# A change to a kernel

A Trainium2 kernel in raw Bass. Each change is traced through the code before it is run; then its result is given, and at the end why.

## The inputs

From the reference program:

~~~python
D_MODEL = 1024
BATCH = 1
SEQ = 1024
DEPTH = 1
HEAD_DIM = 64
N_Q_HEADS = 8
N_KV_HEADS = 2
Q_PER_KV = N_Q_HEADS // N_KV_HEADS
ATTN_WIDTH = N_Q_HEADS * HEAD_DIM
KV_WIDTH = N_KV_HEADS * HEAD_DIM
WINDOW = 128
BLOCK = 128
N_BUCKETS = 32
MAX_DISTANCE = 128
CONV_WIDTH = D_MODEL - ATTN_WIDTH
CONV_GROUPS = 8
CONV_K = 3
IN_PROJ_WIDTH = ATTN_WIDTH + 2 * KV_WIDTH + 3 * CONV_WIDTH
D_FF = -(-8 * D_MODEL // (3 * 256)) * 256
N_MOD = 6
EPS = 1e-6
NEG_INF = -1e30
kernel_name = "hymba_swa_sink_shortconv_adaln_block"
_drawn_inputs = setup_inputs
def setup_inputs(seed: int = 0) -> dict:
    key = jax.random.key(seed)
    ks = jax.random.split(key, 20)
    f32 = jnp.float32
    n = lambda k, shape, scale: (jax.random.normal(k, shape, f32) * scale)
    return {
        "x": n(ks[0], (BATCH, SEQ, D_MODEL), 1.0),
        "c": n(ks[1], (BATCH, D_MODEL), 1.0),
        "rel_bias": n(ks[2], (N_BUCKETS, N_Q_HEADS), 0.5),
        "w_ada": n(ks[3], (DEPTH, D_MODEL, N_MOD * D_MODEL), D_MODEL ** -0.5),
        "b_ada": n(ks[4], (DEPTH, N_MOD * D_MODEL), 0.01),
        "g_norm1": 1.0 + n(ks[5], (DEPTH, D_MODEL), 0.02),
        "w_in": n(ks[6], (DEPTH, D_MODEL, IN_PROJ_WIDTH), D_MODEL ** -0.5),
        "sinks": n(ks[7], (DEPTH, N_Q_HEADS), 1.0),
        "conv_w": n(ks[8], (DEPTH, CONV_K, CONV_WIDTH), CONV_K ** -0.5),
        "g_attn_out": 1.0 + n(ks[9], (DEPTH, ATTN_WIDTH), 0.02),
        "g_conv_out": 1.0 + n(ks[10], (DEPTH, CONV_WIDTH), 0.02),
        "w_out": n(ks[11], (DEPTH, D_MODEL, D_MODEL), D_MODEL ** -0.5),
        "g_norm2": 1.0 + n(ks[12], (DEPTH, D_MODEL), 0.02),
        "w_gu": n(ks[13], (DEPTH, D_MODEL, 2 * D_FF), D_MODEL ** -0.5),
        "w_down": n(ks[14], (DEPTH, D_FF, D_MODEL), D_FF ** -0.5),
        "g_final": 1.0 + n(ks[15], (D_MODEL,), 0.02),
    }
def setup_inputs(seed=0):
    import zlib
    import numpy as np
    out = dict(_drawn_inputs(seed))
    spreads = {}
    factors = {'b_ada': 3.245,
     'g_norm1': 3.761,
     'sinks': 29.827,
     'g_attn_out': 69.672,
     'g_conv_out': 68.246,
     'g_norm2': 14.32,
     'g_final': 21.585}
    for name, (base, spread) in spreads.items():
        noise = np.random.default_rng([zlib.crc32(name.encode()), seed]).standard_normal(out[name].shape)
        drawn = base * np.exp(spread * noise) if base else spread * noise
        out[name] = __import__('jax').numpy.asarray(drawn.astype(out[name].dtype))
    for name, factor in factors.items():
        out[name] = (out[name] * factor).astype(out[name].dtype)
    return out
~~~

## The kernel

This version passes the check below. Parts that the changes do not touch are left out, as marked.

~~~python
from contextlib import ExitStack
import concourse.bass as bass
from concourse import mybir
P = 128
SEQ = 1024
D = 1024
HEAD = 64
HQ = 8
HKV = 2
G = HQ // HKV
ATTN = HQ * HEAD
KVW = HKV * HEAD
CONV = D - ATTN
TAPS = 3
WIDTH_IN = ATTN + 2 * KVW + 3 * CONV
FF = 2816
BUCKETS = 32
WINDOW = 128
MAX_DISTANCE = 128
EPS = 1e-6
MASKED = -1e30
KC = D // P
NT = SEQ // P
HALF = 512
QC = ATTN // P
CC = CONV // P
NQKV = QC + 2
FIRST_LOWS = 2
GROUPS = KC // 2
SLOTS = 3
FG = FF // (2 * P)
DIAGS = 2 * WINDOW + P
V_COND, V_GN1, V_GAIN, V_TAPS = 0, KC, 2 * KC, 3 * KC
V_ROWS = V_TAPS + TAPS * CC
F32 = mybir.dt.float32
F32R = mybir.dt.float32r
I32 = mybir.dt.int32
ALU = mybir.AluOpType
ACT = mybir.ActivationFunctionType
AX = mybir.AxisListType
CONV_ORDER = list(range(QC, KC))
ATTN_ORDER = list(range(QC))
WO_ORDER = CONV_ORDER + ATTN_ORDER
WO_PLACE = [2, 3, 4, 5, 6, 7, 1, 0]
WO_EARLY = 3
WO_AT = {k: WO_PLACE[n] for n, k in enumerate(WO_ORDER)}
WO_BUF = [0, 0, 0, 1, 0, 2, 1, 0]
def hymba_layer(nc, x, c, rel_bias, w_ada, b_ada, g_norm1, w_in, sinks, conv_w, g_attn_out,
                g_conv_out, w_out, g_norm2, w_gu, w_down, g_final, bucket_table, out):
    ctx = ExitStack()
    with ctx:
        def sb(name, shape, dt=F32, stack=ctx):
            return stack.enter_context(nc.sbuf_tensor(name, shape, dt))
        def sem(name):
            return ctx.enter_context(nc.semaphore(name))
# ... lines 56 to 58 left out
        res = sb("res", [P, NT, KC, P])
        rows = sb("rows", [P, 4, D])
        ident = sb("ident", [P, P])
        ones = sb("ones", [P, P])
        vrow = sb("vrow", [V_ROWS, P])
        vcol = sb("vcol", [P, V_ROWS])
        cond = sb("cond", [P, KC])
        mod1 = sb("mod1", [P, 2 * KC])
# ... lines 67 to 85 left out
            bias = sb("bias", [P, HQ, 2 * P], F32, fa)
# ... lines 87 to 91 left out
        ada1_acc = cbuf[:, :, :].rearrange("p a n -> p (a n)")
# ... lines 93 to 97 left out
            xT = sb("xT", [P, KC, SEQ], F32, fs)
# ... lines 99 to 105 left out
        with ExitStack() as fc:
# ... lines 107 to 109 left out
            raw11 = sb("raw11", [P, KC, P], F32, fc)
            gu1 = sb("gu1", [P, 2, 2, KC, P], F32R, fc)
            wd = sb("wd", [P, 2, 2, D], F32R, fc)
            act = sb("act", [P, 2, 2, SEQ], F32R, fc)
            hid = sb("hid", [P, 2, HALF], F32, fc)
            wd_raw0 = sb("wd_raw0", [P, D], F32, fc)
            raw01 = sb("raw01", [P, KC, P], F32, fc)
            wd_raw1 = sb("wd_raw1", [P, D], F32, fc)
        gu_raw = [[raw00, raw01], [raw10, raw11]]
        gu = [gu0, gu1]
        wd_raw = [wd_raw0, wd_raw1]
        ps = ctx.enter_context(nc.psum_tensor("ps", [P, 8, HALF], F32))
        ps_scores = ps[:, 2:4, :].rearrange("p b (g k) -> p (b g) k", g=2)
        ps_pT = ps[:, 4:6, :].rearrange("p b (g c q) -> p (b g) c q", g=2, c=2)
        ps_pv = ps[:, 6, 0:G * HEAD].rearrange("p (g d) -> p g d", g=G)
        ps_col = ps[:, 6, 256:256 + CC * NT].rearrange("p (i t) -> p i t", i=CC)
        ps_turn = ps[:, 7, :].rearrange("p (c q) -> p c q", c=QC)
        diag_dram = nc.dram_tensor("diag_dram", (HQ, P, DIAGS), F32, kind="Internal").ap()
        names = """vec_loaded bias_row_loaded table_loaded gn2_loaded
            ident_made const_made vec_turned vec_copied cond_made x_summed x_scaled x_turned x_copied
            ada1_init ada1_added mod_summed mod_made
            h_full h_hi h_lo h_lo_done wi_lo_first
            wi_loaded wi_hi wi_lo proj_done proj_copied xc_used b_used
            ada3_init ada3_init_row ada3_added ada3_summed ada3_made
            ada2_init ada2_init_row ada2_added ada2_summed ada2_made ada2_rows_set
# ... lines 135 to 143 left out
        S = {n: sem(n) for n in names}
# ... lines 145 to 161 left out
        def wi_loads(n):
            if n < QC:
                return [(wi_raw[:, :, u * HEAD:(u + 1) * HEAD],
                         w_in_v[:, :, (u * QC + n) * HEAD:(u * QC + n + 1) * HEAD]) for u in range(HKV)]
            return [(wi_raw[:, k:k + KC // 2, :], w_in_v[:, k:k + KC // 2, n * P:(n + 1) * P]) for k in (0, KC // 2)]
        def triple_loads(i, j):
            first = ATTN + 2 * KVW + (CONV, 2 * CONV, 0)[j]
            return [(wi_raw[:, k:k + KC // 2, :],
                     w_in_v[:, k:k + KC // 2, first:first + CONV][:, :, bass.ds(i * P, P)]) for k in (0, KC // 2)]
        block = ctx.enter_context(nc.Block())
        @block.sync
        def _(sp):
# ... lines 174 to 179 left out
            sp.wait_ge(S["ada1_init"], 1)
            sp.dma_start(ada1_acc[0:1, :], b_ada[0:2 * D].rearrange("(a n) -> a n", a=1)).then_inc(S["bias_row_loaded"], 16)
            def wait_split(n):
                if isinstance(n, int) and n <= FIRST_LOWS:
                    sp.wait_ge(S["wi_lo_first"], n)
                else:
                    sp.wait_ge(S["wi_lo"], n - FIRST_LOWS)
            def load_wi(n, loads):
                if not (isinstance(n, int) and n == 0):
                    wait_split(n)
                for dst, src in loads:
                    sp.dma_start(dst, src).then_inc(S["wi_loaded"], 16)
            def load_ada1(g):
                for part in range(2):
                    for m in range(2):
                        sp.dma_start(ada1_raw[:, part, g, :, m, :],
                                     w_ada.rearrange("(a k p) n -> a p k n", a=2, p=P)[part][:, :, m * D + g * 2 * P:m * D + (g + 1) * 2 * P]).then_inc(
                            ada1_loaded[part][g], 16)
            load_wi(0, wi_loads(0))
            load_ada1(0)
            for t in range(NT):
                sp.dma_start(res[:, t, :, :].rearrange("p k n -> p (k n)"), x_t[t]).then_inc(x_loaded[t], 16)
            load_wi(1, wi_loads(1))
            load_ada1(1)
# ... lines 204 to 230 left out
            def ada3_load(i, k):
                if k >= 2:
                    sp.wait_ge(S["ada3_added"], KC * i + k - 1)
                sp.dma_start(ADA3_RAW[k % 2], w_ada[k * P:(k + 1) * P, bass.ds((i + 3) * D, D)].rearrange(
                    "p (t n) -> p t n", t=NT if k % 2 == 0 else 2)).then_inc(ada3_loaded[k % 2], 16)
# ... lines 236 to 263 left out
            for t in range(NT):
# ... lines 265 to 267 left out
                else:
                    sp.wait_ge(S["stg_lo"], t - 1)
                sp.dma_start(res[:, t, :, :].rearrange("p k n -> p (k n)"), x_t[t]).then_inc(x_loaded[t], 16)
            sp.wait_ge(S["wo_hi"], KC)
            sp.wait_ge(S["wo_lo"], KC - WO_EARLY)
            sp.dma_start(rows[:, 0, :], g_final.rearrange("(a n) -> a n", a=1).broadcast_to([P, D])).then_inc(S["gf_loaded"], 16)
            def load_gu(g, slot):
                for m in range(2):
                    sp.dma_start(gu_raw[slot][m][:],
                                 w_gu_v[:, m][:, :, bass.ds(g * 2 * P + slot * P, P)]).then_inc(gu_loaded[slot], 16)
            def load_wd(g):
                for cch in range(2):
                    sp.dma_start(wd_raw[cch][:], w_down[bass.ds((2 * g + cch) * P, P), :]).then_inc(wd_loaded[cch], 16)
# ... lines 281 to 291 left out
            for t in range(NT):
                if t < NT - 1:
                    sp.wait_ge(S["y_made"], t + 1)
                else:
                    sp.wait_ge(S["y_made_v"], 1)
                sp.dma_start(out_t[t], res[:, t, :, :].rearrange("p k n -> p (k n)")).then_inc(S["stored"], 16)
            sp.wait_ge(S["stored"], 16 * NT)
        @block.gpsimd
        def _(pool):
            pool.memset(ident[:], 0.0)
            pool.memset(ones[:], 1.0).then_inc(S["const_made"], 1)
            pool.drain()
            pool.affine_select(out=ident[:], in_=ident[:], compare_op=ALU.not_equal, fill=1.0, base=0,
                               pattern=[[-1, P]], channel_multiplier=1).then_inc(S["ident_made"], 1)
            for n in range(FIRST_LOWS):
                pool.wait_ge(S["wi_hi"], n + 1)
                pool.tensor_tensor(wi[:, n, 1, :, :], wi_raw[:], wi[:, n, 0, :, :], ALU.subtract).then_inc(S["wi_lo_first"], 1)
            for k in range(KC):
                pool.wait_ge(S["h_full"], k + 1)
                pool.tensor_tensor(h[:, 1, k, :], xT[:, k, :], h[:, 0, k, :], ALU.subtract).then_inc(S["h_lo"], 1)
            def stage_q(b, after):
                if after is not None:
                    pool.wait_ge(S["scores_done"], after)
                w = P if isinstance(b, int) and b == 0 else 2 * P
                pool.tensor_copy(ks[:, 2 * P - w:2 * P], qkv[:, QC, bass.ds((b + 1) * P - w, w)])
                pool.tensor_copy(qs[:], qkv[:, 0:QC, bass.ds(b * P, P)]).then_inc(S["q_staged"], 1)
            pool.wait_ge(S["proj_copied"], 2 * NQKV)
            pool.wait_ge(S["h_lo_done"], 1)
            stage_q(0, None)
            def wo_low_early(n):
                pool.wait_ge(S["wo_hi"], n + 1)
                pool.tensor_tensor(wo[:, WO_PLACE[n], 1, :], wo_raw[0][:], wo[:, WO_PLACE[n], 0, :], ALU.subtract).then_inc(S["wo_lo_early"], 1)
            def body(i, first, last):
                stage_q(2 * i + 1, 4 * i + 2)
# ... lines 326 to 344 left out
            def shift(t):
                pool.wait_ge(S["h2_scaled"], t + 1)
                pool.tensor_tensor(htmp[:], htmp[:], rows[:, 1, :], ALU.add).then_inc(S["h2_shifted"], 1)
            for t in range(2, NT):
                pool.wait_ge(S["stg_hi"], t + 1)
                pool.tensor_tensor(h[:, 1, :, t * P:(t + 1) * P], res[:, t, :, :], h[:, 0, :, t * P:(t + 1) * P],
                                   ALU.subtract).then_inc(S["stg_lo"], 1)
            for t in range(NT):
                shift(t)
# ... lines 354 to 363 left out
        def _(a):
            a.wait_ge(S["vec_copied"], 1)
            a.activation(cond[:], vcol[:, V_COND:V_COND + KC], ACT.Silu).then_inc(S["cond_made"], 1)
            def split_wi(n, slot):
                a.wait_ge(S["wi_loaded"], 32 * n + 32)
                if not (isinstance(n, int) and n < SLOTS):
                    a.wait_ge(S["proj_done"], 2 * (n - SLOTS + 1))
                a.activation(wi[:, slot, 0, :, :], wi_raw[:], ACT.Copy).then_inc(S["wi_hi"], 1)
            for t in range(NT):
                if t == 0:
                    split_wi(0, 0)
                a.wait_ge(x_loaded[t], 16)
                xt = res[:, t, :, :].rearrange("p k n -> p (k n)")
                a.activation(xT[:, 7 if t % 2 else 6, :], xt, ACT.Square, accum_out=sumsq[:, t:t + 1]).then_inc(S["x_summed"], 1)
                a.drain()
            for t in range(NT):
                a.wait_ge(S["x_turned"], t + 1)
                a.activation(xT[:, :, t * P:(t + 1) * P],
                             ps[:, 2 + 2 * (t % 2):4 + 2 * (t % 2), :].rearrange("p b (k n) -> p (b k) n", n=P),
                             ACT.Copy).then_inc(S["x_copied"], 1)
                if t == 3:
                    split_wi(1, 1)
            a.drain()
            for k in range(KC):
                a.wait_ge(S["mod_made"], k // 2 + 1)
                a.activation(h[:, 0, k, :], xT[:, k, :], ACT.Identity, scale=mod1[:, KC + k:KC + k + 1],
                             bias=mod1[:, k:k + 1]).then_inc(S["h_hi"], 1)
                a.activation(xT[:, k, :], xT[:, k, :], ACT.Identity, scale=mod1[:, KC + k:KC + k + 1],
                             bias=mod1[:, k:k + 1]).then_inc(S["h_full"], 1)
                if k == 1:
                    split_wi(2, 2)
            with a.Fori(0, 2) as i:
                for j in range(3):
                    for half in range(2):
                        a.wait_ge(S["proj_done"], (3 * i + j) * 2 + half + 1)
                        a.activation(qkv[:, bass.ds(3 * i + j, 1), half * HALF:(half + 1) * HALF].rearrange("p a n -> p (a n)"),
                                     ps[:, 2 * j + half, :], ACT.Copy).then_inc(S["proj_copied"], 1)
                    split_wi(3 * i + j + SLOTS, j)
            a.wait_ge(S["v_turned"], 1)
            a.activation(vtok[:], ps[:, 4:6, :].rearrange("p b (t n) -> p (b t) n", n=P), ACT.Copy).then_inc(S["v_copied"], 1)
            a.wait_ge(S["max_ready"], 1)
            def exps(u, b, width):
                a.wait_ge(S["max_ready"], u + 1)
                for g in range(G):
                    a.activation(s[:, b, g, 2 * P - width:2 * P], s[:, b, g, 2 * P - width:2 * P], ACT.Exp,
                                 bias=negmax[:, b, g:g + 1], accum_out=psum_p[:, b, g:g + 1])
                a.activation(esink[:, b, :], sinkarg[:, b, :], ACT.Exp).then_inc(S["probs_ready"], 1)
            def copy_pT(u, b, width):
                a.wait_ge(S["probs_turned"], u + 1)
                cs = slice(2 - width // P, 2)
                a.activation(pT[:, b, :, cs, :], ps_pT[:, :, cs, :], ACT.Copy).then_inc(S["probsT_copied"], 1)
            def copy_c(i, half):
                a.wait_ge(S["proj_done"], 2 * (NQKV + 3 * i) + half + 1)
                if half == 0 and not (isinstance(i, int) and i == 0):
                    a.wait_ge(S["conv_taps"], i)
                a.activation(cbuf[:, 0, half * HALF:(half + 1) * HALF], ps[:, 0 + half, :], ACT.Copy).then_inc(S["proj_copied"], 1)
            def copy_attnT(b):
                a.wait_ge(S["attn_turned"], b + 1)
                a.activation(res[:, bass.ds(b, 1), 0:QC, :].rearrange("p a c q -> p (a c) q"), ps_turn, ACT.Copy).then_inc(S["attnT_copied"], 1)
            def square_attn(b, u):
                a.wait_ge(S["pv_read"], u + 1)
                a.activation(junk, attn[:], ACT.Square, accum_out=sumsq[:, bass.ds(b, 1)]).then_inc(S["attn_squared"], 1)
                a.drain()
            junk = ps[:, 7, :]
            def stage_hi(t):
                a.activation(h[:, 0, :, t * P:(t + 1) * P], res[:, t, :, :], ACT.Copy).then_inc(S["stg_hi"], 1)
            def wo_high(n):
                a.wait_ge(S["wo_scaled"], n + 1)
                if n == 0:
                    a.wait_ge(S["q_staged"], NT)
                if n == WO_EARLY:
                    a.wait_ge(S["conv_summed"], CC)
                    a.wait_ge(S["proj_done"], 2 * (NQKV + 3 * CC))
                a.activation(wo[:, WO_PLACE[n], 0, :], wo_raw[WO_BUF[n]][:], ACT.Copy).then_inc(S["wo_hi"], 1)
            def body(i, first, last):
                u, b = 4 * i, 2 * i
# ... lines 440 to 479 left out
            def split_gu(g, slot, first=False):
                a.wait_ge(gu_loaded[slot], 32 * g + 32)
                if not first:
                    a.wait_ge(S["up_done"], 4 * (g - 1) + 2 * slot + 2)
                for m in range(2):
                    ins = a.activation(gu[slot][:, 0, m, :, :], gu_raw[slot][m][:], ACT.Copy)
                ins.then_inc(S["gu_hi"], 1)
            def square_x1(t):
                a.wait_ge(S["x1_done"], 2 * t + 2)
                a.activation(ps[:, 6:8, :].rearrange("p b n -> p (b n)"), res[:, bass.ds(t, 1), :, :].rearrange("p a k n -> p (a k n)"), ACT.Square,
                             accum_out=sumsq[:, bass.ds(t, 1)]).then_inc(S["x1_squared"], 1)
            def h2_high(t):
                a.wait_ge(S["h2_turned"], t + 1)
                a.activation(h[:, 0, :, t * P:(t + 1) * P], ps[:, 4:6, :].rearrange("p b (k n) -> p (b k) n", n=P), ACT.Copy).then_inc(S["h2_hi"], 1)
            a.wait_ge(S["x1_done"], 4)
            for t in range(NT):
# ... lines 496 to 504 left out
            def silu(n, half):
                a.wait_ge(S["gate_done"], 2 * n + half + 1)
                if not (isinstance(n, int) and n == 0):
                    a.wait_ge(S["act_lo"], 2 * n - 1 + half)
                a.activation(hid[:, half, :], ps[:, 2 * half, :], ACT.Silu).then_inc(S["silu_done"], 1)
            def act_high(n, slot, half):
                a.wait_ge(S["hid_done"], 2 * n + half + 1)
                a.activation(act[:, 0, slot, half * HALF:(half + 1) * HALF], hid[:, half, :], ACT.Copy).then_inc(S["act_hi"], 1)
            split_gu(0, 1, True)
            def wd_high(g, first):
                for cch in range(2):
                    a.wait_ge(S["wd_scaled"], 2 * g + cch + 1)
                    if not first:
                        a.wait_ge(S["down_done"], 2 * NT * g)
                    a.activation(wd[:, 0, cch, :], wd_raw[cch][:], ACT.Copy).then_inc(S["wd_hi"], 1)
            def ff(g, first, last):
                if not first:
                    wd_high(g, first)
                for slot in range(2):
                    for half in range(2):
                        silu(2 * g + slot, half)
                        act_high(2 * g + slot, slot, half)
                    if first and slot == 0:
                        wd_high(g, first)
                    if not last:
                        split_gu(g + 1, slot)
# ... lines 531 to 534 left out
            def scale_y(first_tile, end):
                for t in range(first_tile, end):
                    a.wait_ge(S["y_inv"], 1 if t < 4 else 2 if t < 6 else 3)
                    a.wait_ge(S["y_gained"], t + 1)
                    r = res[:, t, :, :].rearrange("p k n -> p (k n)")
                    a.activation(r, r, ACT.Copy, scale=inv[:, t:t + 1]).then_inc(S["y_made"], 1)
            a.wait_ge(S["act_lo"], 4 * FG)
            for t in range(NT):
# ... lines 543 to 550 left out
        def _(v):
            def inv_sqrt(dst, src, width, scale, done=None):
                m, y, w = nwt[:, 0, 0:width], nwt[:, 1, 0:width], nwt[:, 2, 0:width]
                v.tensor_scalar(m, src, scale, EPS, ALU.mult, ALU.add)
# ... lines 555 to 569 left out
                v.drain()
            v.memset(ada1_acc, 0.0).then_inc(S["ada1_init"], 1)
            v.memset(rows[:, 1, :], 1.0).then_inc(S["ada2_rows_set"], 1)
            v.memset(addend[:], 0.0)
            v.drain()
            v.memset(addend[:, 2:3], 1.0)
            v.wait_ge(S["vec_turned"], 1)
            v.tensor_copy(vcol[:], ps[:, 6, 0:V_ROWS]).then_inc(S["vec_copied"], 1)
            v.wait_ge(S["cond_made"], 1)
            v.wait_ge(S["bias_row_loaded"], 16)
            def wi_low(n, slot):
                v.wait_ge(S["wi_hi"], n + 1)
                v.tensor_tensor(wi[:, slot, 1, :, :], wi_raw[:], wi[:, slot, 0, :, :], ALU.subtract).then_inc(S["wi_lo"], 1)
            def ada1_add(g, ks):
                for k in ks:
                    if k % (KC // 2) == 0:
                        v.wait_ge(ada1_loaded[2 * k // KC][g], 32)
                    v.drain()
                    acc = ada1_acc.rearrange("p (m n) -> p m n", m=2)[:, :, g * 2 * P:(g + 1) * 2 * P]
                    ins = v.scalar_tensor_tensor(acc, ada1_raw[:, 2 * k // KC, g, k % (KC // 2), :, :], cond[:, k:k + 1], acc, ALU.mult, ALU.add)
                if k == KC - 1:
                    ins.then_inc(S["ada1_added"], 1)
            def mod(g):
                k = 2 * g
                v.wait_ge(S["mod_summed"], g + 1)
                v.tensor_copy(mod1[:, k:k + 2], ps[:, 7 - g % 2, k:k + 2])
                v.scalar_tensor_tensor(mod1[:, KC + k:KC + k + 2], ps[:, 7 - g % 2, KC + k:KC + k + 2], 1.0, vcol[:, V_GN1 + k:V_GN1 + k + 2],
                                       ALU.add, ALU.mult).then_inc(S["mod_made"], 1)
            def x_scale(first_tile, end):
                v.wait_ge(S["x_summed"], end)
                inv_sqrt(inv[:, first_tile:end], sumsq[:, first_tile:end], end - first_tile, 1.0 / D)
                for t in range(first_tile, end):
                    xt = res[:, t, :, :].rearrange("p k n -> p (k n)")
                    v.tensor_scalar(xt, xt, inv[:, t:t + 1], None, ALU.mult).then_inc(S["x_scaled"], 1)
            ada1_add(0, range(KC))
            x_scale(0, NT // 2)
            mod(0)
            x_scale(NT // 2, NT)
            ada1_add(1, range(KC))
            wi_low(2, 2)
            mod(1)
            ada1_add(2, range(KC))
            mod(2)
            ada1_add(3, range(KC))
            mod(3)
            v.drain()
            v.wait_ge(S["h_lo"], KC)
            v.memset(den[:], 1.0).then_inc(S["h_lo_done"], 1)
            v.wait_ge(S["mod_summed"], GROUPS)
            v.memset(ada2_acc, 0.0).then_inc(S["ada2_init"], 1)
            def ada2_add(k):
                v.drain()
                v.wait_ge(ada2_loaded[k % 4], 16 * (k // 4) + 16)
                v.scalar_tensor_tensor(ada2_acc, ADA2_RAW[k % 4], cond[:, k:k + 1], ada2_acc,
                                       ALU.mult, ALU.add).then_inc(S["ada2_added"], 1)
            wi_low(3, 0)
            v.wait_ge(S["diag_summed"], 1)
            v.tensor_tensor(diag, ps[0:HQ, 7, 0:DIAGS], diag, ALU.add).then_inc(S["diag_made"], 1)
            v.tensor_scalar(nsink[:], sink[:], -1.0, None, ALU.mult)
# ... lines 629 to 643 left out
            def softmax_head(u, b, width, kv):
# ... lines 645 to 648 left out
                v.scalar_tensor_tensor(s[:, b, :, cols], ps_scores[:, :, cols], HEAD ** -0.5,
                                       bias[:, kv * G:(kv + 1) * G, cols], ALU.mult, ALU.add).then_inc(S["scores_read"], 1)
                v.drain()
                v.tensor_reduce(den[:], s[:, b, :, cols], AX.X, ALU.max)
# ... lines 653 to 656 left out
            def normalise(u, b, kv):
                v.wait_ge(S["probs_ready"], u + 1)
                v.tensor_tensor(rden[:], psum_p[:, b, :], esink[:, b, :], ALU.add)
                v.drain()
                v.reciprocal(rden[:], rden[:])
                v.drain()
                v.wait_ge(S["pv_done"], u + 1)
                v.tensor_tensor(attn[:, kv * G * HEAD:(kv + 1) * G * HEAD].rearrange("p (g d) -> p g d", g=G), ps_pv,
                                rden[:].rearrange("p (g a) -> p g a", a=1).broadcast_to([P, G, HEAD]),
                                ALU.mult).then_inc(S["pv_read"], 1)
            def gate_c(i, half):
                v.wait_ge(S["proj_done"], 2 * (NQKV + 3 * i + 1) + half + 1)
                v.wait_ge(S["proj_copied"], 2 * NQKV + 2 * i + half + 1)
                u = cbuf[:, 0, half * HALF:(half + 1) * HALF]
                v.tensor_tensor(u, ps[:, half, :], u, ALU.mult).then_inc(S["xc_used"], 1)
            def taps(i):
                v.wait_ge(S["conv_base"], i + 1)
                for lag in (1, 2):
                    if lag == 2:
                        v.drain()
                    y = cbuf[:, 1, lag:SEQ]
                    ins = v.scalar_tensor_tensor(y, cbuf[:, 0, 0:SEQ - lag], vcol[:, bass.ds(V_TAPS + (2 - lag) * CC + i, 1)], y,
                                                 ALU.mult, ALU.add)
                ins.then_inc(S["conv_taps"], 1)
                v.drain()
            def gate_b(i, half):
                v.wait_ge(S["proj_done"], 2 * (NQKV + 3 * i + 2) + half + 1)
                t0 = half * NT // 2
                v.tensor_tensor(res[:, t0:t0 + NT // 2, bass.ds(QC + i, 1), :].rearrange("p t a n -> p t (a n)"),
                                ps[:, half, :].rearrange("p (t n) -> p t n", n=P),
                                cbuf[:, 1, half * HALF:(half + 1) * HALF].rearrange("p (t n) -> p t n", n=P),
                                ALU.mult).then_inc(S["b_used"], 1)
            def ada3_add(i, k):
                v.drain()
                if k == 0:
                    v.wait_ge(S["ada3_init_row"], 16 * i + 16)
                v.wait_ge(ada3_loaded[k % 2], 64 * i + 16 * (k // 2) + 16)
                acc = ADA3_ACC[k % 2]
                v.scalar_tensor_tensor(acc, ADA3_RAW[k % 2], cond[:, k:k + 1], acc, ALU.mult, ALU.add).then_inc(S["ada3_added"], 1)
            def ada3_row(i):
                v.wait_ge(S["ada3_summed"], i + 1)
                v.memset(rows[:, 3, :], 1.0)
                v.drain()
                row = rows[:, bass.ds(i + 1, 1), :].rearrange("p a n -> p (a n)")
                v.scalar_tensor_tensor(row, ps[:, 4:6, :].rearrange("p b n -> p (b n)"), addend[:, bass.ds(i + 1, 1)], row,
                                       ALU.add, ALU.mult).then_inc(S["ada3_made"], 1)
            def wo_scale(n):
                k, b = WO_ORDER[n], WO_BUF[n]
                v.wait_ge(wo_loaded[b], 16 * WO_BUF[:n + 1].count(b))
                raw = wo_raw[b][:]
                v.scalar_tensor_tensor(raw, raw, vcol[:, V_GAIN + k:V_GAIN + k + 1], rows[:, 0, :], ALU.mult, ALU.mult).then_inc(S["wo_scaled"], 1)
            def wo_low(n):
                v.wait_ge(S["wo_hi"], n + 1)
                v.tensor_tensor(wo[:, WO_PLACE[n], 1, :], wo_raw[WO_BUF[n]][:], wo[:, WO_PLACE[n], 0, :], ALU.subtract).then_inc(S["wo_lo"], 1)
            def body(i, first, last):
                u = 4 * i
# ... lines 713 to 743 left out
                if last:
# ... lines 745 to 747 left out
                    for t in range(2):
                        v.wait_ge(S["stg_hi"], t + 1)
                        v.tensor_tensor(h[:, 1, :, t * P:(t + 1) * P], res[:, t, :, :], h[:, 0, :, t * P:(t + 1) * P],
                                        ALU.subtract).then_inc(S["stg_lo_first"], 1)
                    normalise(u + 3, 1, 1)
                else:
# ... lines 754 to 776 left out
            def gu_low(g, slot):
                v.wait_ge(S["gu_hi"], 2 * g + slot + 1)
                for m in range(2):
                    ins = v.tensor_tensor(gu[slot][:, 1, m, :, :], gu_raw[slot][m][:], gu[slot][:, 0, m, :, :], ALU.subtract)
                ins.then_inc(S["gu_lo"], 1)
            def norm2(t):
                v.wait_ge(S["x1_squared"], t + 1)
                inv_sqrt(rden[:, 0:1], sumsq[:, t:t + 1], 1, 1.0 / D)
                if t:
                    v.wait_ge(S["h2_turned"], t)
                v.scalar_tensor_tensor(htmp[:], res[:, t, :, :].rearrange("p k n -> p (k n)"), rden[:, 0:1], rows[:, 2, :],
                                       ALU.mult, ALU.mult).then_inc(S["h2_scaled"], 1)
            def h2_low(t):
                v.wait_ge(S["h2_hi"], t + 1)
                v.tensor_tensor(h[:, 1, :, t * P:(t + 1) * P], ps[:, 4:6, :].rearrange("p b (k n) -> p (b k) n", n=P),
                                h[:, 0, :, t * P:(t + 1) * P], ALU.subtract).then_inc(S["h2_lo"], 1)
            def add_out(t):
                v.wait_ge(x_loaded[t], 32)
                for half in range(2):
                    v.wait_ge(S["out_done"], 2 * t + half + 1)
                    bank = 4 * (t == 1) + 2 * half
                    r = res[:, t, half * 4:half * 4 + 4, :].rearrange("p k n -> p (k n)")
                    v.scalar_tensor_tensor(r, ps[:, bank, :], inv[:, NT + t:NT + t + 1], r, ALU.mult, ALU.add)
                    v.drain()
                    v.scalar_tensor_tensor(r, ps[:, bank + 1, :], inv[:, t:t + 1], r, ALU.mult, ALU.add).then_inc(S["x1_done"], 1)
# ... lines 802 to 819 left out
            def times_up(n, slot, half):
                v.wait_ge(S["silu_done"], 2 * n + half + 1)
                v.wait_ge(S["up_done"], 2 * n + half + 1)
                v.tensor_tensor(hid[:, half, :], ps[:, 2 * half + 1, :], hid[:, half, :], ALU.mult).then_inc(S["hid_done"], 1)
                v.wait_ge(S["act_hi"], 2 * n + half + 1)
                v.tensor_tensor(act[:, 1, slot, half * HALF:(half + 1) * HALF], hid[:, half, :],
                                act[:, 0, slot, half * HALF:(half + 1) * HALF], ALU.subtract).then_inc(S["act_lo"], 1)
            def add_down(g, t, half):
                m = 2 * t + half
                v.wait_ge(S["down_done"], 2 * NT * g + m + 1)
                r = res[:, t, half * 4:half * 4 + 4, :].rearrange("p k n -> p (k n)")
                v.tensor_tensor(r, ps[:, 4 + m % 4, :], r, ALU.add).then_inc(S["res_added"], 1)
            gu_low(0, 1)
            def wd_low(g):
                for cch in range(2):
                    v.wait_ge(S["wd_hi"], 2 * g + cch + 1)
                    v.tensor_tensor(wd[:, 1, cch, :], wd_raw[cch][:], wd[:, 0, cch, :], ALU.subtract).then_inc(S["wd_lo"], 1)
            def ff(g, last, first=False):
                if not first:
# ... lines 839 to 859 left out
            def inv_y(first_tile, end):
                v.wait_ge(S["y_squared"], end)
                inv_sqrt(inv[:, first_tile:end], sumsq[:, first_tile:end], end - first_tile, 1.0 / D, S["y_inv"])
# ... lines 863 to 867 left out
        def _(pe):
            def product(o, lhs, rhs, ks, first, last):
                ins = None
                for n, k in enumerate(ks):
                    for m, (a_, b_) in enumerate(((0, 0), (0, 1), (1, 0))):
                        ins = pe.matmul(o, lhs(a_, k), rhs(b_, k), start=first and n == 0 and m == 0,
                                        stop=last and n == len(ks) - 1 and m == 2)
                return ins
            pe.wait_ge(S["vec_loaded"], 80)
            pe.wait_ge(S["ident_made"], 1)
            pe.transpose(ps[:, 6, 0:V_ROWS], vrow[:], ident[0:V_ROWS, 0:V_ROWS]).then_inc(S["vec_turned"], 1)
            def mod_sum(g):
                if g >= 2:
                    pe.wait_ge(S["mod_made"], g - 1)
                pe.wait_ge(S["ada1_added"], g + 1)
                for n in (2 * g, 2 * g + 1, KC + 2 * g, KC + 2 * g + 1):
                    ins = pe.matmul(ps[:, 7 - g % 2, n:n + 1], ada1_acc[:, n * P:(n + 1) * P], ones[:, 0:1], start=True, stop=True)
                ins.then_inc(S["mod_summed"], 1)
            def project(bank, slot, half):
                ins = product(ps[:, bank, :], lambda a_, k: wi[:, slot, a_, k, :],
                              lambda b_, k: h[:, b_, k, half * HALF:(half + 1) * HALF], range(KC), True, True)
                ins.then_inc(S["proj_done"], 1)
            def project_group(n, g, b_):
                for k in (2 * g, 2 * g + 1):
                    if n == 0:
                        pe.wait_ge(S["h_lo" if b_ else "h_hi"], k + 1)
                    for half in range(2):
                        for a_ in ((0,) if b_ else (0, 1)):
                            ins = pe.matmul(ps[:, 2 * n + half, :], wi[:, n, a_, k, :], h[:, b_, k, half * HALF:(half + 1) * HALF],
                                            start=k == 0 and b_ == 0 and a_ == 0, stop=k == KC - 1 and b_ == 1)
                        if k == KC - 1 and b_ == 1:
                            ins.then_inc(S["proj_done"], 1)
            for t in range(NT):
                pe.wait_ge(S["x_scaled"], t + 1)
                if t >= 2:
                    pe.wait_ge(S["x_copied"], t - 1)
                for k in range(KC):
                    ins = pe.transpose(ps[:, 2 + 2 * (t % 2) + k // 4, (k % 4) * P:(k % 4 + 1) * P], res[:, t, k, :], ident[:])
                ins.then_inc(S["x_turned"], 1)
                if t == 1:
                    pe.wait_ge(S["const_made"], 1)
                    pe.wait_ge(S["vec_copied"], 1)
                    mod_sum(0)
            for g in range(GROUPS):
                for n in range(SLOTS):
                    if g == 0:
                        if n < FIRST_LOWS:
                            pe.wait_ge(S["wi_lo_first"], n + 1)
                        else:
                            pe.wait_ge(S["wi_lo"], n + 1 - FIRST_LOWS)
                        if n == 1:
                            pe.wait_ge(S["x_copied"], NT)
                    project_group(n, g, 0)
                if g < GROUPS - 1:
                    mod_sum(g + 1)
                for n in range(SLOTS):
                    project_group(n, g, 1)
            pe.wait_ge(S["table_loaded"], 64)
            pe.wait_ge(S["mod_made"], GROUPS)
            pe.matmul(ps[0:HQ, 7, 0:DIAGS], rtab[:], btab, start=True, stop=True).then_inc(S["diag_summed"], 1)
            for n in range(SLOTS, NQKV):
                pe.wait_ge(S["wi_lo"], n + 1 - FIRST_LOWS)
                for half in range(2):
                    pe.wait_ge(S["proj_copied"], 2 * (n - SLOTS) + half + 1)
                    project(2 * (n - SLOTS) + half, n % SLOTS, half)
                if n == NQKV - 2:
                    pe.wait_ge(S["ada2_added"], KC)
                    pe.wait_ge(S["diag_made"], 1)
                    for half in range(2):
                        ins = pe.matmul(ps[:, 6 + half, :], ones[:], ada2_acc[:, half * HALF:(half + 1) * HALF], start=True, stop=True)
                    ins.then_inc(S["ada2_summed"], 1)
            pe.wait_ge(S["proj_copied"], 2 * NQKV)
# ... lines 940 to 942 left out
            def scores(u, b, kv, w):
                pe.wait_ge(S["q_staged"], b + 1)
                if not (isinstance(u, int) and u == 0):
                    pe.wait_ge(S["scores_read"], u)
                r = slice(kv * HEAD, (kv + 1) * HEAD)
                for g in range(G):
                    ins = pe.matmul(ps_scores[:, g, 2 * P - w:2 * P], qs[r, g, :], ks[r, 2 * P - w:2 * P], start=True, stop=True)
                ins.then_inc(S["scores_done"], 1)
            def turn_probs(u, buf, w):
                pe.wait_ge(S["probs_ready"], u + 1)
                if not (isinstance(u, int) and u == 0):
                    pe.wait_ge(S["probsT_copied"], u)
                else:
                    pe.wait_ge(S["v_copied"], 1)
                for g in range(G):
                    for cch in range(2 - w // P, 2):
                        ins = pe.transpose(ps_pT[:, g, cch, :], s[:, buf, g, cch * P:(cch + 1) * P], ident[:])
                ins.then_inc(S["probs_turned"], 1)
            def pv(u, b, buf, kv, w):
                pe.wait_ge(S["probsT_copied"], u + 1)
                if not (isinstance(u, int) and u == 0):
                    pe.wait_ge(S["pv_read"], u)
                chunks = range(2 - w // P, 2)
                for g in range(G):
                    for cch in chunks:
                        vals = vtok[:, bass.ds(b - 1 + cch, 1), kv * HEAD:(kv + 1) * HEAD].rearrange("p a d -> p (a d)")
                        ins = pe.matmul(ps_pv[:, g, :], pT[:, buf, g, cch, :], vals, start=cch == chunks[0], stop=cch == 1)
                ins.then_inc(S["pv_done"], 1)
            def turn_attn(b, u):
                pe.wait_ge(S["pv_read"], u + 1)
                pe.wait_ge(S["attn_squared"], b + 1)
                if not (isinstance(b, int) and b == 0):
                    pe.wait_ge(S["attnT_copied"], b)
                for q in range(QC):
                    ins = pe.transpose(ps_turn[:, q, :], attn[:, q * P:(q + 1) * P], ident[:])
                ins.then_inc(S["attn_turned"], 1)
            def sum_conv(i):
                pe.wait_ge(S["conv_squared"], i + 1)
                for t in range(NT):
                    ins = pe.matmul(ps_col[:, bass.ds(i, 1), t:t + 1].rearrange("p a t -> p (a t)"), cbuf[:, 1, t * P:(t + 1) * P], ones[:, 0:1],
                                    start=True, stop=True)
                ins.then_inc(S["conv_summed"], 1)
            def segment(i, g):
                j, half = g // 2, g % 2
                if half == 0:
                    pe.wait_ge(S["wi_lo"], NQKV + 3 * i + j + 1 - FIRST_LOWS)
                if j == 0 and isinstance(i, int) and i == 0:
                    pe.wait_ge(S["proj_copied"], 2 * NQKV - 1 + half)
# ... lines 991 to 997 left out
            def out_part(t, half, k, bank):
                part = WO_ORDER.index(k)
                m = part // QC
                return product(ps[:, bank + 2 * half + m, :], lambda a_, kk: h[:, a_, kk, t * P:(t + 1) * P],
                               lambda b_, kk: wo[:, WO_AT[kk], b_, half * HALF:(half + 1) * HALF], [k],
                               part % QC == 0, part % QC == QC - 1)
            def ada3_sum(i):
                pe.wait_ge(S["ada3_added"], KC * (i + 1))
                pe.wait_ge(S["probsT_copied"], 4 * i + 4)
                for half in range(2):
                    ins = pe.matmul(ps[:, 4 + half, :], ones[:], rows[:, 3, half * HALF:(half + 1) * HALF], start=True, stop=True)
                ins.then_inc(S["ada3_summed"], 1)
# ... lines 1010 to 1051 left out
            def turn_h2(t):
                pe.wait_ge(S["h2_shifted"], t + 1)
                if t == 0:
                    pe.wait_ge(S["x1_done"], 4)
                else:
                    pe.wait_ge(S["h2_lo"], t)
                for k in range(KC):
                    ins = pe.transpose(ps[:, 4 + k // 4, (k % 4) * P:(k % 4 + 1) * P], htmp[:, k * P:(k + 1) * P], ident[:])
                ins.then_inc(S["h2_turned"], 1)
# ... lines 1061 to 1086 left out
            def gate_up(n, slot, half, first):
                for m, done in enumerate((S["gate_done"], S["up_done"])):
# ... lines 1089 to 1093 left out
                    product(ps[:, 2 * half + m, :], lambda a_, k: gu[slot][:, a_, m, k, :],
                            lambda b_, k: h[:, b_, k, half * HALF:(half + 1) * HALF], range(KC), True, True).then_inc(done, 1)
                    if first and half == 0:
                        if m == 1:
# ... lines 1098 to 1100 left out
            def down(g, first):
                pe.wait_ge(S["wd_lo"], 2 * g + 2)
                for t in range(NT):
                    if t % 4 == 0:
                        pe.wait_ge(S["act_lo"], 4 * g + 3 + t // 4)
                    for half in range(2):
                        m = 2 * t + half
                        if not (first and m < 4):
                            pe.wait_ge(S["res_added"], 2 * NT * g + m - 3)
                        product(ps[:, 4 + m % 4, :], lambda a_, cch: act[:, a_, cch, t * P:(t + 1) * P],
                                lambda b_, cch: wd[:, b_, cch, half * HALF:(half + 1) * HALF], range(2), True, True).then_inc(S["down_done"], 1)
            def ff(g, first):
                for slot in range(2):
                    pe.wait_ge(S["gu_lo"], 2 * g + slot + 1)
                    for half in range(2):
                        gate_up(2 * g + slot, slot, half, first and slot == 0)
                down(g, first)
# ... lines 1118 to 1136 left out
_INS = ["x", "c", "rel_bias", "w_ada", "b_ada", "g_norm1", "w_in", "sinks", "conv_w", "g_attn_out",
        "g_conv_out", "w_out", "g_norm2", "w_gu", "w_down", "g_final"]
def kernel(**inputs):
# ... lines 1140 to 1144 left out
    for name in _INS + ["bucket_table"]:
# ... lines 1146 to 1149 left out
        args.append(nc.dram_tensor(f"in_{name}", a.shape, F32, kind="ExternalInput").ap())
    out = nc.dram_tensor("out_0", (SEQ, D), F32, kind="ExternalOutput").ap()
# ... lines 1152 to 1155 left out
~~~

## The check

Each version is built for the chip and then run in the instruction-level simulator with its race detector on. The run must end, and the outputs must be finite and agree with the reference within bounds. A version can fail by a data race, a semaphore race, a deadlock, NaN or inf, wrong values, a read of memory that it has not written, or a refusal by the build. The simulator fills memory that was never written with NaN and refuses most reads of bytes that still belong to an earlier tile.

## Change 1, to the kernel above

~~~diff
--- before.py
+++ after.py
@@ -38,6 +38,8 @@
 ALU = mybir.AluOpType
 ACT = mybir.ActivationFunctionType
 AX = mybir.AxisListType
+PIECES = [(k, slice(half * HALF, (half + 1) * HALF)) for half in range(2) for k in range(2)]
+PIECES += [(k, slice(0, SEQ)) for k in range(2, KC)]
 CONV_ORDER = list(range(QC, KC))
 ATTN_ORDER = list(range(QC))
 WO_ORDER = CONV_ORDER + ATTN_ORDER
@@ -119,6 +121,9 @@
         gu = [gu0, gu1]
         wd_raw = [wd_raw0, wd_raw1]
         ps = ctx.enter_context(nc.psum_tensor("ps", [P, 8, HALF], F32))
+        def x_banks(t):
+            return ps[:, 4 + 2 * (t % 2):6 + 2 * (t % 2), :]
+        MOD_BANK = [3, 6, 7, 6]
         ps_scores = ps[:, 2:4, :].rearrange("p b (g k) -> p (b g) k", g=2)
         ps_pT = ps[:, 4:6, :].rearrange("p b (g c q) -> p (b g) c q", g=2, c=2)
         ps_pv = ps[:, 6, 0:G * HEAD].rearrange("p (g d) -> p g d", g=G)
@@ -306,9 +311,9 @@
             for n in range(FIRST_LOWS):
                 pool.wait_ge(S["wi_hi"], n + 1)
                 pool.tensor_tensor(wi[:, n, 1, :, :], wi_raw[:], wi[:, n, 0, :, :], ALU.subtract).then_inc(S["wi_lo_first"], 1)
-            for k in range(KC):
-                pool.wait_ge(S["h_full"], k + 1)
-                pool.tensor_tensor(h[:, 1, k, :], xT[:, k, :], h[:, 0, k, :], ALU.subtract).then_inc(S["h_lo"], 1)
+            for n, (k, tokens) in enumerate(PIECES):
+                pool.wait_ge(S["h_full"], n + 1)
+                pool.tensor_tensor(h[:, 1, k, tokens], xT[:, k, tokens], h[:, 0, k, tokens], ALU.subtract).then_inc(S["h_lo"], 1)
             def stage_q(b, after):
                 if after is not None:
                     pool.wait_ge(S["scores_done"], after)
@@ -376,21 +381,28 @@
                 xt = res[:, t, :, :].rearrange("p k n -> p (k n)")
                 a.activation(xT[:, 7 if t % 2 else 6, :], xt, ACT.Square, accum_out=sumsq[:, t:t + 1]).then_inc(S["x_summed"], 1)
                 a.drain()
-            for t in range(NT):
+            def copy_xT(t):
                 a.wait_ge(S["x_turned"], t + 1)
-                a.activation(xT[:, :, t * P:(t + 1) * P],
-                             ps[:, 2 + 2 * (t % 2):4 + 2 * (t % 2), :].rearrange("p b (k n) -> p (b k) n", n=P),
-                             ACT.Copy).then_inc(S["x_copied"], 1)
-                if t == 3:
-                    split_wi(1, 1)
+                a.activation(xT[:, :, t * P:(t + 1) * P], x_banks(t).rearrange("p b (k n) -> p b k n", n=P), ACT.Copy).then_inc(S["x_copied"], 1)
+            def make_h(n):
+                k, tokens = PIECES[n]
+                a.wait_ge(S["mod_made"], k // 2 + 1)
+                a.activation(h[:, 0, k, tokens], xT[:, k, tokens], ACT.Identity, scale=mod1[:, KC + k:KC + k + 1],
+                             bias=mod1[:, k:k + 1]).then_inc(S["h_hi"], 1)
+                a.activation(xT[:, k, tokens], xT[:, k, tokens], ACT.Identity, scale=mod1[:, KC + k:KC + k + 1],
+                             bias=mod1[:, k:k + 1]).then_inc(S["h_full"], 1)
+            for t in range(NT // 2):
+                copy_xT(t)
+            split_wi(1, 1)
             a.drain()
-            for k in range(KC):
-                a.wait_ge(S["mod_made"], k // 2 + 1)
-                a.activation(h[:, 0, k, :], xT[:, k, :], ACT.Identity, scale=mod1[:, KC + k:KC + k + 1],
-                             bias=mod1[:, k:k + 1]).then_inc(S["h_hi"], 1)
-                a.activation(xT[:, k, :], xT[:, k, :], ACT.Identity, scale=mod1[:, KC + k:KC + k + 1],
-                             bias=mod1[:, k:k + 1]).then_inc(S["h_full"], 1)
-                if k == 1:
+            make_h(0)
+            make_h(1)
+            for t in range(NT // 2, NT):
+                copy_xT(t)
+            a.drain()
+            for n in range(2, len(PIECES)):
+                make_h(n)
+                if n == 3:
                     split_wi(2, 2)
             with a.Fori(0, 2) as i:
                 for j in range(3):
@@ -592,8 +604,8 @@
             def mod(g):
                 k = 2 * g
                 v.wait_ge(S["mod_summed"], g + 1)
-                v.tensor_copy(mod1[:, k:k + 2], ps[:, 7 - g % 2, k:k + 2])
-                v.scalar_tensor_tensor(mod1[:, KC + k:KC + k + 2], ps[:, 7 - g % 2, KC + k:KC + k + 2], 1.0, vcol[:, V_GN1 + k:V_GN1 + k + 2],
+                v.tensor_copy(mod1[:, k:k + 2], ps[:, MOD_BANK[g], k:k + 2])
+                v.scalar_tensor_tensor(mod1[:, KC + k:KC + k + 2], ps[:, MOD_BANK[g], KC + k:KC + k + 2], 1.0, vcol[:, V_GN1 + k:V_GN1 + k + 2],
                                        ALU.add, ALU.mult).then_inc(S["mod_made"], 1)
             def x_scale(first_tile, end):
                 v.wait_ge(S["x_summed"], end)
@@ -606,14 +618,14 @@
             mod(0)
             x_scale(NT // 2, NT)
             ada1_add(1, range(KC))
+            mod(1)
             wi_low(2, 2)
-            mod(1)
             ada1_add(2, range(KC))
             mod(2)
             ada1_add(3, range(KC))
             mod(3)
             v.drain()
-            v.wait_ge(S["h_lo"], KC)
+            v.wait_ge(S["h_lo"], len(PIECES))
             v.memset(den[:], 1.0).then_inc(S["h_lo_done"], 1)
             v.wait_ge(S["mod_summed"], GROUPS)
             v.memset(ada2_acc, 0.0).then_inc(S["ada2_init"], 1)
@@ -881,45 +893,57 @@
                     pe.wait_ge(S["mod_made"], g - 1)
                 pe.wait_ge(S["ada1_added"], g + 1)
                 for n in (2 * g, 2 * g + 1, KC + 2 * g, KC + 2 * g + 1):
-                    ins = pe.matmul(ps[:, 7 - g % 2, n:n + 1], ada1_acc[:, n * P:(n + 1) * P], ones[:, 0:1], start=True, stop=True)
+                    ins = pe.matmul(ps[:, MOD_BANK[g], n:n + 1], ada1_acc[:, n * P:(n + 1) * P], ones[:, 0:1], start=True, stop=True)
                 ins.then_inc(S["mod_summed"], 1)
             def project(bank, slot, half):
                 ins = product(ps[:, bank, :], lambda a_, k: wi[:, slot, a_, k, :],
                               lambda b_, k: h[:, b_, k, half * HALF:(half + 1) * HALF], range(KC), True, True)
                 ins.then_inc(S["proj_done"], 1)
-            def project_group(n, g, b_):
+            def project_group(n, g, b_, halves=(0, 1)):
                 for k in (2 * g, 2 * g + 1):
                     if n == 0:
-                        pe.wait_ge(S["h_lo" if b_ else "h_hi"], k + 1)
-                    for half in range(2):
+                        pe.wait_ge(S["h_lo" if b_ else "h_hi"], k + 1 + 2 * (1 if g else halves[-1]))
+                    for half in halves:
                         for a_ in ((0,) if b_ else (0, 1)):
                             ins = pe.matmul(ps[:, 2 * n + half, :], wi[:, n, a_, k, :], h[:, b_, k, half * HALF:(half + 1) * HALF],
                                             start=k == 0 and b_ == 0 and a_ == 0, stop=k == KC - 1 and b_ == 1)
                         if k == KC - 1 and b_ == 1:
                             ins.then_inc(S["proj_done"], 1)
-            for t in range(NT):
+            def turn_x(t):
                 pe.wait_ge(S["x_scaled"], t + 1)
                 if t >= 2:
                     pe.wait_ge(S["x_copied"], t - 1)
                 for k in range(KC):
-                    ins = pe.transpose(ps[:, 2 + 2 * (t % 2) + k // 4, (k % 4) * P:(k % 4 + 1) * P], res[:, t, k, :], ident[:])
+                    ins = pe.transpose(x_banks(t)[:, k // 4, (k % 4) * P:(k % 4 + 1) * P], res[:, t, k, :], ident[:])
                 ins.then_inc(S["x_turned"], 1)
-                if t == 1:
-                    pe.wait_ge(S["const_made"], 1)
-                    pe.wait_ge(S["vec_copied"], 1)
-                    mod_sum(0)
-            for g in range(GROUPS):
+            turn_x(0)
+            turn_x(1)
+            pe.wait_ge(S["const_made"], 1)
+            pe.wait_ge(S["vec_copied"], 1)
+            mod_sum(0)
+            for t in range(2, 6):
+                turn_x(t)
+            pe.wait_ge(S["wi_lo_first"], 1)
+            project_group(0, 0, 0, (0,))
+            pe.wait_ge(S["wi_lo_first"], 2)
+            project_group(1, 0, 0, (0,))
+            turn_x(6)
+            turn_x(7)
+            project_group(0, 0, 1, (0,))
+            project_group(1, 0, 1, (0,))
+            pe.wait_ge(S["x_copied"], NT)
+            mod_sum(1)
+            for b_ in range(2):
+                for n in range(2):
+                    project_group(n, 0, b_, (1,))
+            pe.wait_ge(S["wi_lo"], 1)
+            project_group(2, 0, 0)
+            project_group(2, 0, 1)
+            for g in range(1, GROUPS):
                 for n in range(SLOTS):
-                    if g == 0:
-                        if n < FIRST_LOWS:
-                            pe.wait_ge(S["wi_lo_first"], n + 1)
-                        else:
-                            pe.wait_ge(S["wi_lo"], n + 1 - FIRST_LOWS)
-                        if n == 1:
-                            pe.wait_ge(S["x_copied"], NT)
+                    if n == SLOTS - 1 and g < GROUPS - 1:
+                        mod_sum(g + 1)
                     project_group(n, g, 0)
-                if g < GROUPS - 1:
-                    mod_sum(g + 1)
                 for n in range(SLOTS):
                     project_group(n, g, 1)
             pe.wait_ge(S["table_loaded"], 64)
~~~

### Trace

1. The diff, hunk by hunk.
 - `PIECES`: (0,0:512), (1,0:512), (0,512:1024), (1,512:1024), then (k,0:1024) for k=2..7; 10 entries.
 - `x_banks(t)`: banks 4,5 for even t, 6,7 for odd t (before: 2,3 and 4,5). `MOD_BANK = [3,6,7,6]` (before 7,6,7,6).
 - gpsimd: `h[:,1]` by pieces, `h_lo` now reaches 10.
 - ScalarE: `copy_xT`, `make_h`, order changed; the copy now reads a 4-D pattern.
 - VectorE: `mod` banks, `mod(1)` before `wi_low(2, 2)`, `h_lo` wait of 10.
 - TensorE: `mod_sum` banks, `project_group` with halves, `turn_x`, new order.

2. Names and shapes. `PIECES` uses HALF, SEQ, KC, all defined above it. `x_banks(t)` is [P,2,512]; rearranged it is [P,2,4,128]. The output `xT[:, :, t*P:(t+1)*P]` is [P,8,128]. Does the activation accept unlike shapes of equal count? Both hold 1024 elements per partition in the same order. The passing code already pairs unlike shapes: `stage_hi` writes `h[:, 0, :, 128]`, [P,8,128], from an equal shape, while `wi_low` is equal too; `ada1_add` pairs [P,2,256] with [P,2,256]. The norm is equal shapes, so this pair needs a closer look. Input [P,2,4,128] has k contiguous across banks (bank stride 512 = 4*128), so its pattern merges to 1024 elements. `copy_pT` in the passing code uses matching 4-D shapes. The printed lines do not show a builder shape check; the element count is equal and each engine walks its pattern in order, so values land right. This stays as a small build risk.

3. PSUM bank 6 at the start. `vec_turned` transpose writes `ps[:, 6, 0:V_ROWS]`; VectorE reads it at `vec_copied`. Now `turn_x(1)` writes banks 6,7. Does anything order it behind the copy? TensorE waits `x_scaled >= 2` before `turn_x(1)`. VectorE increments `x_scaled` in `x_scale`, after `v.tensor_copy(vcol...)`, and between them it waits `cond_made`, which ScalarE raises after `vec_copied >= 1`. So the copy is complete. Closed through `x_scaled`, `cond_made`.

4. `mod_sum(0)` writes bank 3, columns 0,1,8,9, after `ada1_added >= 1`. Bank 3 has no earlier user in this version. VectorE `mod(0)` reads bank 3 after `mod_summed >= 1`. Next writer of bank 3 is `project_group(1, 0, b_, (1,))` (bank 2*1+1=3). It comes after `mod_sum(1)`, and n=0 waited `h_hi`, raised behind `mod_made >= 1`. The `mod_made` increment sits on the second reader. Is the first, `v.tensor_copy`, complete? VectorE is a strict FIFO queue and ends in order. `project_group(0,0,0,(0,))` waits `h_hi >= 1`, so bank 3 is free.
 The (0,) half writes banks 0 and 2 only; bank 2 is not read by `mod(0)`.

5. Copies of x. `turn_x(t)` for t>=2 waits `x_copied >= t-1`: t=2 waits 1, t=3 waits 2, t=5 waits 4, t=6 waits 5, t=7 waits 6. ScalarE runs `copy_xT(0..3)`, so `x_copied` reaches 4, then `split_wi(1, 1)`, then `make_h(0)`, `make_h(1)`, then `copy_xT(4..7)`. TensorE before its first `project_group` has turned up to t=5, needing `x_copied >= 4`: met. `make_h(0)` waits `mod_made >= 1`, needing `mod_sum(0)`: issued after `turn_x(1)`, which needs `ada1_added >= 1` from `ada1_add(0)`, the first VectorE work. No cycle. `split_wi(1,1)` waits `wi_loaded >= 64`; the load `load_wi(1)` waits `wi_lo_first >= 1`, from gpsimd after `wi_hi >= 1`. Met.
 VectorE: `x_scale(0,4)`, `mod(0)` waits `mod_summed >= 1`, requiring `x_scaled >= 2`: met. Then `x_scale(4,8)` gives turns 4..7.

6. `project_group(0,0,0,(0,))`: waits `h_hi >= k+1+2*0` = 1 and 2, pieces 0 and 1. Then `wi_lo_first >= 2` for n=1, needs `split_wi(1,1)`, which precedes `make_h`. gpsimd order: `wi_lo_first` twice, then h pieces. Met.
 `turn_x(6)` needs `x_copied >= 5`, `copy_xT(4)` comes after `make_h(1)`, whose waits are satisfied. `turn_x(6)` needs `x_scaled >= 7`, `x_scale(4,8)` after `mod(0)`. Met.
 `project_group(0,0,1,(0,))` waits `h_lo >= 1,2`, gpsimd needs `h_full >= 1,2`. Met.

7. Bank 6 for `mod_sum(1)`: `x_copied >= 8` stands before it, and tiles 1,3,5,7 were copied from 6,7. `ada1_added >= 2` needs `ada1_add(1)`; its data `load_ada1(1)` follows `load_wi(1)` in the sync queue. `mod(1)` reads bank 6 after `mod_summed >= 2`. Now `mod(1)` precedes `wi_low(2,2)`: does `mod(1)` need anything behind `wi_low`? `mod_sum(1)` needs `x_copied >= 8`, only `copy_xT` work. Free.
 After this TensorE runs half 1: n=0 waits `h_hi >= k+1+2`, 3 and 4; pieces 2,3 are (0,512:),(1,512:). Then b_=1 waits `h_lo` 3,4. Right pieces. ScalarE `make_h(2)`, `make_h(3)` wait `mod_made >= 1`. `split_wi(2,2)` after n=3 waits `wi_loaded >= 96`; load 2 waits `wi_lo_first >= 2`. Then `wi_low(2,2)` waits `wi_hi >= 3`; TensorE waits `wi_lo >= 1`. `mod(1)` done by then. Met.

8. `project_group(2,0,0)` writes banks 4,5: all x copies done at `x_copied >= 8`. `h_hi` for n=2 has no wait, but n=0 has waited up to 4. Both halves of k=0,1 done for hi and lo. Closed.
 Start flags: half 0 of bank 0 begins with k=0,b_=0,a_=0, clearing the bank; half 1 is bank 1. Each bank gets one start: banks 0,2 in the (0,) call, 1,3 in the (1,) call, 4,5 in n=2. Intervening `mod_sum` and transposes touch banks 3 (earlier), 6, 7, 4..7 before 4,5 start. Bank 3's start comes after `mod(0)`. No cleared partial sum.

9. g=1: n=0 waits `h_hi >= k+1+2` = 5,6 for k=2,3; pieces 4,5 are k=2,3. g=3, k=7 waits 10, the last. Low likewise, `h_lo` 10. `mod_sum(2)` now before n=2: it waits `mod_made >= 1`, `ada1_added >= 3`, bank 7. Last user of bank 7: x tile 7, copied. g=1 n=0 needs `mod_made >= 2`, available from `mod(1)`. VectorE `ada1_add(2)` after `wi_low`. g=2: `mod_sum(3)` waits `mod_made >= 2`, bank 6, and `mod(1)` read it. g=3: no mod_sum, `g < GROUPS - 1` guard. All four sums are issued: 0,1,2,3. g=2 n=0 waits h_hi 7, which needs `mod_made >= 3`, from `mod_sum(2)` issued in g=1. Good.
 Later `diag_summed` on bank 7 waits `mod_made >= 4`.

10. xT hazards. The Square scratch writes `xT[:, 6/7, :]` over all tokens on ScalarE, each followed by `a.drain()`, then copies. `make_h(0)` reads tokens 0:512 of k=0, from copies 0..3, followed by `a.drain()`. Second drain precedes `make_h(2)`. `make_h` writes xT[k] in place after reading it into h: same engine, and the same pair of instructions as before the change. Does `copy_xT(4)` touch tokens 0:512? No, 512:640. gpsimd reading xT[k,0:512] while ScalarE writes xT[:,512:] is disjoint. gpsimd reads `h[:,0]` after `h_full`, which follows `h_hi`.
 mod1 reads: `mod_made >= 1` covers columns 0,1,8,9; VectorE `mod(1)` writes 2,3,10,11, disjoint.
 Does h or xT alias the ada1 regions? `ada1_raw` layout is in left-out lines; if it overlaid h, an earlier write of h[:,0,0:2] could meet `ada1_add(1)` reads. Before the change h[:,0,0] was likewise written after `mod_made >= 1`, with loads for groups 1..3 outstanding; writes to k=2.. still wait the same `mod_made`.

11. The wait counts elsewhere. Outside TensorE (step 9), the printed waits: `h_lo`, VectorE 10; `h_full`, gpsimd 10. Left-out sync lines may wait on `h_lo` or `h_full`, `x_turned`, `x_copied`, `mod_made`; the diff does not touch them. A wait such as `h_lo >= KC` on sync for reusing xT would now pass two pieces early; `h_lo_done`, printed, exists for the whole and stands after 10. The hidden lines decide this and are not guessed at. PE's `proj_done` order: increments for n=0..2 only in g=3, halves (0,1), unchanged.

12. Weighing. Riskiest new accesses are bank 3 between `mod(0)` and the half-1 projection, closed by `pe.wait_ge(S["h_hi"]...)` behind `mod_made`, and bank 6 between the vector transpose and `turn_x(1)`, closed by `x_scaled`. Remaining doubt lies in the unlike pattern shapes of `copy_xT` and in unseen waits. The forecast is a pass.

Verdict before the run: it passes the check (chance of passing: 82 in 100).

### Result

The version passed the check.

## Why change 1 passed

A near version read memory that it had not written, or went out of bounds:

~~~text
RuntimeError: Attempt to read data for sbuf tensor xT (id: 41) accessed memory that's potentially conflicting with
  - attn (line 55, 
~~~

From that version to this one:

~~~diff
--- before.py
+++ after.py
@@ -123,5 +123,6 @@
         ps = ctx.enter_context(nc.psum_tensor("ps", [P, 8, HALF], F32))
         def x_banks(t):
-            return ps[:, 4:6, :] if t % 2 == 0 else ps[:, 1:4:2, :]
+            return ps[:, 4 + 2 * (t % 2):6 + 2 * (t % 2), :]
+        MOD_BANK = [3, 6, 7, 6]
         ps_scores = ps[:, 2:4, :].rearrange("p b (g k) -> p (b g) k", g=2)
         ps_pT = ps[:, 4:6, :].rearrange("p b (g c q) -> p (b g) c q", g=2, c=2)
@@ -604,6 +605,6 @@
                 k = 2 * g
                 v.wait_ge(S["mod_summed"], g + 1)
-                v.tensor_copy(mod1[:, k:k + 2], ps[:, 7 - g % 2, k:k + 2])
-                v.scalar_tensor_tensor(mod1[:, KC + k:KC + k + 2], ps[:, 7 - g % 2, KC + k:KC + k + 2], 1.0, vcol[:, V_GN1 + k:V_GN1 + k + 2],
+                v.tensor_copy(mod1[:, k:k + 2], ps[:, MOD_BANK[g], k:k + 2])
+                v.scalar_tensor_tensor(mod1[:, KC + k:KC + k + 2], ps[:, MOD_BANK[g], KC + k:KC + k + 2], 1.0, vcol[:, V_GN1 + k:V_GN1 + k + 2],
                                        ALU.add, ALU.mult).then_inc(S["mod_made"], 1)
             def x_scale(first_tile, end):
@@ -625,5 +626,5 @@
             mod(3)
             v.drain()
-            v.wait_ge(S["h_lo"], KC)
+            v.wait_ge(S["h_lo"], len(PIECES))
             v.memset(den[:], 1.0).then_inc(S["h_lo_done"], 1)
             v.wait_ge(S["mod_summed"], GROUPS)
@@ -893,5 +894,5 @@
                 pe.wait_ge(S["ada1_added"], g + 1)
                 for n in (2 * g, 2 * g + 1, KC + 2 * g, KC + 2 * g + 1):
-                    ins = pe.matmul(ps[:, 7 - g % 2, n:n + 1], ada1_acc[:, n * P:(n + 1) * P], ones[:, 0:1], start=True, stop=True)
+                    ins = pe.matmul(ps[:, MOD_BANK[g], n:n + 1], ada1_acc[:, n * P:(n + 1) * P], ones[:, 0:1], start=True, stop=True)
                 ins.then_inc(S["mod_summed"], 1)
             def project(bank, slot, half):
@@ -931,6 +932,6 @@
             project_group(0, 0, 1, (0,))
             project_group(1, 0, 1, (0,))
+            pe.wait_ge(S["x_copied"], NT)
             mod_sum(1)
-            pe.wait_ge(S["x_copied"], NT)
             for b_ in range(2):
                 for n in range(2):
~~~

The easiest break is the handover of `xT`. `PIECES` has 4 + 6 = 10 entries, so gpsimd now does ten low-part subtractions, each reading `xT` and adding one to `h_lo`. VectorE must not release those bytes before the tenth. `v.wait_ge(S["h_lo"], len(PIECES))` stands before the `h_lo_done` increment, and gpsimd's own wait on `h_lo_done` precedes `stage_q(0, None)`.

The near version already had ten pieces but kept `v.wait_ge(S["h_lo"], KC)`, that is 8. VectorE could pass with pieces 9 and 10 (k = 6 and 7) still unread. It then writes `den` and `ada2_acc` and goes on. The message says a read of `xT` met bytes that conflict with tensors including `attn`, which fits this early reuse. The full list is cut and the buffer layout is left out, so the exact writer is only likely. The differing PSUM lines touch no SBUF placement.

The rule comes from the code and the message: a count that guards reuse must reach the increment of the last access to the bytes being reused. The PSUM banks hold too: `mod_sum(0)` uses bank 3 until `mod_made`, and `pe.wait_ge(S["x_copied"], NT)` precedes `mod_sum(1)` in bank 6, which the tile copies also use.

On a chip. No chip run of this version is shown, and a pass in the simulator leaves that open.

The trace in hindsight. The forecast was right. Step 11 touched the deciding count, "VectorE 10", but only in passing; step 12 ranked banks 3 and 6 as riskiest, while the near run broke on `xT`.

Step 2: "The passing code already pairs unlike shapes" is false for its examples; `stage_hi` pairs [P, 8, 128] with [P, 8, 128], as the step half admits. Step 5: "`ada1_add(0)`, the first VectorE work" is false; memsets and the `vcol` copy precede it.

The pass settles for the build that `copy_xT` may pair [P, 2, 4, 128] with [P, 8, 128]. The doubts in steps 10 and 11 about overlays and sync waits rested on left-out lines; the check found no fault there.

To carry over. When a loop that increments a semaphore is split into more pieces, recount every wait on that semaphore, above all one that guards reuse of the buffer the loop reads.
